# A change to a kernel

A Trainium2 kernel in raw Bass. Each change is traced through the code before it is run; then its result is given, and at the end why.

## The inputs

From the reference program:

~~~python
D_MODEL = 1024
BATCH = 1
SEQ = 1024
DEPTH = 1
DEC_BATCH = 8
DEC_SEQ = 1
PAST_LEN = 2048
PAGE_SIZE = 128
RW_HEADS = 8
RW_HEAD = 64
RW_WIDTH = RW_HEADS * RW_HEAD
DECAY_LORA = 64
AAA_LORA = 64
GATE_LORA = 128
RW_COLS = 3 * RW_WIDTH + DECAY_LORA + AAA_LORA + GATE_LORA
RW_GN_EPS = 1e-5 * RW_HEAD * RW_HEAD
DA_HEADS = 4
DA_QK = 64
DA_V = 2 * DA_QK
DA_QK_WIDTH = 2 * DA_HEADS * DA_QK
DA_V_WIDTH = DA_HEADS * DA_V
DA_COLS = 2 * DA_QK_WIDTH + DA_V_WIDTH
GATE_COLS = 2 * D_MODEL
IN_COLS = RW_COLS + DA_COLS + GATE_COLS
D_FF = 128 * ((8 * D_MODEL // 3 + 127) // 128)
ROPE_THETA = 10000.0
Q_BLOCK = 128
NORM_EPS = 1e-6
F32 = jnp.float32
kernel_name = "rwkv7_diffattn_macaron_hybrid_step"
~~~

The reference program's inputs, by name, type and shape:

~~~text
x_prompt: float32 [1, 1024, 1024]
x_sample: float32 [8, 1, 1024]
cache_k: float32 [1, 160, 128, 8, 64]
cache_v: float32 [1, 160, 128, 4, 128]
state_wkv: float32 [1, 8, 8, 64, 64]
state_shift: float32 [1, 8, 1792]
page_table: int32 [8, 16]
ffn1_norm: float32 [1, 1024]
ffn1_up: float32 [1, 1024, 5632]
ffn1_down: float32 [1, 2816, 1024]
mix_norm: float32 [1, 1024]
w_in: float32 [1, 1024, 5376]
gate_bias: float32 [1, 2048]
rw_mu: float32 [1, 1792]
rw_w0: float32 [1, 512]
rw_w2: float32 [1, 64, 512]
rw_a0: float32 [1, 512]
rw_a2: float32 [1, 64, 512]
rw_g2: float32 [1, 128, 512]
rw_k_k: float32 [1, 512]
rw_k_a: float32 [1, 512]
rw_r_k: float32 [1, 8, 64]
rw_ln_w: float32 [1, 512]
rw_ln_b: float32 [1, 512]
da_lq1: float32 [1, 64]
da_lk1: float32 [1, 64]
da_lq2: float32 [1, 64]
da_lk2: float32 [1, 64]
da_subln: float32 [1, 512]
w_proj_a: float32 [1, 512, 1024]
w_proj_b: float32 [1, 512, 1024]
w_out: float32 [1, 1024, 1024]
ffn2_norm: float32 [1, 1024]
ffn2_up: float32 [1, 1024, 5632]
ffn2_down: float32 [1, 2816, 1024]
final_norm: float32 [1024]
~~~

## The kernel

This version passes the check below. Parts that the changes do not touch are left out, as marked.

~~~python
import concourse.bass as bass
from concourse import mybir
from concourse.alu_op_type import AluOpType as ALU
from contextlib import ExitStack
import math
import numpy as np
F32 = mybir.dt.float32
F32R = mybir.dt.float32r
I32 = mybir.dt.int32
ACT = mybir.ActivationFunctionType
AX = mybir.AxisListType.X
ds = bass.ds
P = 128
# ... lines 14 to 17 left out
NT = NP + NS
# ... lines 19 to 22 left out
FT = 22
# ... lines 24 to 27 left out
HP = 4
# ... lines 29 to 45 left out
SPILLED = FT - KEPT
# ... lines 47 to 55 left out
ROW["lambda"] = NROWS
NROWS += 2
CONST_COLS = [("ident", 128), ("ones", 128), ("block_ones", 128), ("top_ones", 128), ("bottom_ones", 128),
              ("causal", 128), ("ident_stack", 64), ("strict", 128), ("incl", 128), ("row_heads", 128), ("strict_neg", 64),
              ("pair_ts_neg", 64), ("pair_st", 64)] + [(f"level{l}", 64) for l in range(LEVELS)]
LOOP_CONSTS = "strict"
CONST_AT = {}
NCONST = 0
for _name, _n in CONST_COLS:
    CONST_AT[_name] = NCONST
    NCONST += _n
def shape_constants():
    table = np.zeros((P, NCONST), np.float32)
    r = np.arange(P)
    def put(name, a):
        table[:, CONST_AT[name]:CONST_AT[name] + a.shape[1]] = a
    put("ident", np.eye(P))
    put("ones", np.ones((P, P)))
    put("block_ones", (r[:, None] // 64 == r[None, :] // 64) * 1.0)
    put("top_ones", (r[:, None] < 64) * np.ones((P, P)))
    put("bottom_ones", (r[:, None] >= 64) * np.ones((P, P)))
    put("causal", np.where(r[None, :] <= r[:, None], 0.0, -1e30))
    put("ident_stack", (r[:, None] % 64 == np.arange(64)[None, :]) * 1.0)
    s, t = r[:, None], r[None, :]
    put("strict", (s < t) * 1.0)
    put("incl", (s <= t) * 1.0)
    put("row_heads", (s % 32 == t // 64) * 1.0)
    s, t = s % 64, t[:, :64]
    put("strict_neg", (s < t) * -1.0)
    put("pair_ts_neg", ((s // 2 == t // 2) & (s > t)) * -1.0)
    put("pair_st", ((s // 2 == t // 2) & (s < t)) * 1.0)
    for l in range(LEVELS):
        half = 2 << l
        put(f"level{l}", ((s // (2 * half) == t // (2 * half)) & (s // half % 2 == 0) & (t // half % 2 == 1)) * 1.0)
    pos = np.concatenate([np.arange(NP), np.full(NS, PAGES * PAGE)]).astype(np.float32)
    inv = (np.float32(10000.0) ** (-np.arange(32, dtype=np.float32) / np.float32(32))).astype(np.float32)
    ang = (pos[None, :] * inv[r % 32][:, None]).astype(np.float32)
    sign = np.where(r % 64 < 32, 1.0, -1.0).astype(np.float32)[:, None]
    rot = np.stack([np.cos(ang), np.sin(ang) * sign], 1).astype(np.float32)
    fresh = np.broadcast_to((np.arange(NP) % C != MID).astype(np.float32), (P, NP)).copy()
    return table, rot, fresh
UNITS = ZT + GT
GROUPS_OF = [0 if n == 0 else 2 if n in (15, 20, 26) else 1 for n in range(UNITS)]
HALF_OF = [n for n in range(UNITS) for _ in range(GROUPS_OF[n])]
PREP_AT = [4, 10, 16, 22]
SIDE = sorted([(1, 3, "rows", 0, 0), (1, 4, "rows", 1, 0), (2, 1, "self", 0, 0), (15, 3, "z_rows", 0, 0)]
              + [(HALF_OF[4 * b], 6, "q", b, 0) for b in range(NS)]
              + [(u + part, 1 + 3 * j, ("w", "a", "kk", "back")[part], h, j)
                 for h, u in enumerate(PREP_AT) for part in range(4) for j in range(1 if part == 2 else 3)])
NSIDE = len(SIDE)
SIDE_AT = {}
# ... lines 107 to 113 stand in the diff
    [("x_saved", 16 * KT), ("gate_saved0", 8 * GT), ("g_stored0", 16 * FT)],
    [("params_loaded2", 16 * len(PARAMS)), ("gate_saved1", 8 * GT), ("g_stored1", 16 * FT)],
    [("rotary_loaded", 16), ("v_stored", 32), ("g_stored2", 16 * FT)], [("q_saved", 16 * HP), ("kk_back", 16 * HP), ("x_spilled0", 64)],
    [("k_saved", 16 * HP), ("b_back", 16 * HP), ("x_spilled1", 64)], [("k_stored0", 16 * HP), ("kp_back", 16 * HP), ("x_in0", 16)],
    [("k_stored1", 16 * HP), ("r_back", 16 * HP), ("x_in1", 16)], [("row_stored", 32), ("v_back", 16 * HP), ("p_in", 64)],
    [("pages_loaded", 16), ("masks_loaded", 16), ("x_back", 32)], [("z_rows_stored", 32), ("wkv_stored", 16), ("l_in", 64)],
    [("state_stored", 16 * NS)],
    [("x_moved0", 9), ("kv_moved0", 8), ("probs_made", 64), ("ck_t1_moved", NC * LEVELS)],
    [("x_moved1", 9), ("kv_moved1", 8), ("w_moved", 32), ("y_root", 1)],
    [("x_high", 9), ("side_moved", NSIDE), ("o_moved", 32), ("ck_tok_moved", 24), ("ya_high", NCH)],
    [("x_squared", 9), ("lam_exp", 1), ("z_act", 2), ("s_exp", 2), ("osum_moved", NS), ("ck_r_moved", NC), ("yb_high", NCH)],
    [("rstd_moved", 3), ("kk_scaled", HP), ("o_sq", 1), ("ck_u_moved", 2 * NC), ("merge_high", KT)],
    [("kk_sq", HP), ("ck_y_out", NC), ("y_moved1", 4)], [("ck_lo_moved", NC), ("o_root", 1), ("op_high", NPROD * FT)],
    [("tok_clear", 1), ("par_moved", 2), ("lam_prod", 1), ("x_scaled", 9), ("rope_done", 8), ("z_place", ZT), ("neg_max", 64),
     ("ck_lt", NC), ("yb_full", NCH), ("merge_full", KT), ("y_moved0", 5)],
    [("x_low", 9), ("vsam_made", HP), ("z_last", ZT), ("w_ready", 32), ("ck_aka", NC), ("yb_split", NCH),
     ("merged", KT)],
    [("ksam_made", 1), ("s_self_prod", 1), ("s_max_part", 1), ("s_shifted", 2), ("s_sum_part", 1),
     ("s_weights", 2), ("o_sample", NS), ("ck_x", NC), ("wkv_made", 1), ("op_low", NPROD * FT)],
    [("q_diag", NS), ("ck_akr", NC), ("ps_read", 6 * FT)],
    [("wsam_made", HP), ("ck_arb", NC), ("gate_ready", 2 * FT)],
    [("run_made", HP), ("ck_x_level", NC * (LEVELS - 1)), ("d_made", 4), ("t3_ready", 1)],
    [("kk_made", HP), ("ck_y_level", NC * LEVELS), ("ya_split", NCH), ("merge_a_free", KT)], [("z_mixed", ZT), ("ck_r_full", NC), ("t23_made", 4)],
    [("norm_inverse", HP), ("ck_s", NC + 1), ("t4_made", 4)],
    [("x_trans", 18), ("kv_trans", 16), ("scores_done", 32), ("ck_blocks", NC), ("y_trans", 9)],
    [("par_trans", 1), ("rstd_rows", 2), ("lam_sums", 1), ("s_sum", 1),
     ("o_sums", 1), ("ck_dy", NC * LEVELS), ("wkv_trans", 1), ("y_parts", 4 * NCH), ("tok_summed", 1)],
    [("side_made", NSIDE), ("w_trans_lo", 32), ("ck_tok", 24), ("product_done", NPROD * FT)],
    [("w_trans_hi", 16), ("ck_t1", NC * LEVELS), ("b11_high", 4), ("t3_high", 1)],
    [("o_done", 32), ("ck_dx", NC * (LEVELS - 1)), ("merge_a", KT)],
    [("value_used", 32), ("ck_r", NC), ("t1_high", 4), ("t4_high", 1)], [("osum_trans", NS), ("ck_u", 16), ("b2_high", 4)],
    [("z_diff", ZT), ("ck_mask", NC * LEVELS), ("sum_made", 4 * FT)], [("b_made", HP), ("ck_at", NC), ("x_scaled2", 4)],
    [("kp_made", HP), ("ck_bt", NC), ("t2_high", 2)],
    [("s_max_all", 1), ("ck_kt", NC), ("b11_ready", 4), ("t2_ready", 2)],
]
PRIMED = {
    "vector": ["w_split0", "w_split1", "psum_free0", "psum_free1"],
    "tensor": ["unit_done0", "unit_done1"],
}
class Events(dict):
    def __init__(self, nc, ctx):
        super().__init__()
        self.nc, self.ctx, self.base = nc, ctx, {}
        for line in LINES:
            shared, total = self.make(line[0][0]), 0
            for name, n in line:
                self[name], self.base[name] = shared, total
                total += n
        for names in PRIMED.values():
            self.base.update((name, 1) for name in names)
    def prime(self, eng, engine):
# ... lines 165 to 171 left out
    def at(self, name, n):
        return self[name], n + self.base.get(name, 0)
def build(nc, A):
    ctx = ExitStack()
    with ctx:
        ev = Events(nc, ctx)
# ... lines 178 to 180 left out
        def at(name, cols, offset=None, dt=F32):
            if offset is None:
                offset = place[0]
                place[0] = (place[0] + cols * 4 + 31) // 32 * 32
            return nc.alloc_sbuf_tensor_at(name, [P, cols], dt, offset=offset)
# ... lines 186 to 190 left out
        def tiles(name, first, n, dt=F32):
# ... lines 192 to 232 left out
        Q = tiles("q_rot", 0, HP)
        Kr = tiles("k_rot", 4, HP)
# ... lines 235 to 326 left out
        q_save, k_save, r_save, v_save, kk_save, b_save, kp_save, cum_save = [
# ... lines 328 to 336 left out
        def ps4(bank, first=0, n=64):
# ... lines 338 to 348 left out
        PAIRS_FFN = FT + len(GROUPS) * KT // 2
# ... lines 350 to 362 left out
        def token_tile(t):
            return slice(t * P, t * P + (P if t < 8 else NS))
# ... lines 365 to 373 left out
        LASTP = FT - 1
        def loop(eng, n, body, end=False):
            if n - end > 0:
                with eng.Fori(0, n - end) as i:
                    body(i, False)
            if end:
                body(n - 1, True)
        def third_of(j):
            return slice(j * CH, (j + 1) * CH)
        def halved(a):
            return a.rearrange("p (c n) -> p c n", c=2)
        def region(bank):
            return PS[:, bank:bank + 2, 0:QUART]
        def op_slot(a, n):
            return a[n % 4 // 2][:, n % 2 * 4:n % 2 * 4 + 4, :]
        def kept(j):
            return (j - SPILLED) % KEPT
        def flat(a):
            return a.rearrange("p a n -> p (a n)")
        def bc(a, n):
            return a.broadcast_to([a.shape[0], a.shape[1], n])
        def over_heads(a):
            return a.unsqueeze(1).broadcast_to([a.shape[0], HP, a.shape[1]])
        def over_blocks(a):
            return a.unsqueeze(1).broadcast_to([a.shape[0], 2 * HP, a.shape[1]])
        def over_both(a):
            return a.unsqueeze(1).unsqueeze(1).broadcast_to([a.shape[0], 2, HP, a.shape[1]])
        def heads8(a):
            return a.rearrange("p x h n -> p (x h) n")
        halves = (slice(0, 64), slice(64, 128))
        def turned(t):
            n = P if t < 8 else NS
            return T[:, t % 2, 0:KT * n].rearrange("p (k n) -> p k n", k=KT)
        def settle(eng):
            if eng is nc.scalar:
                nc.scalar.activation(idle[:, 0:1], idle[:, 1:2], ACT.Copy)
            else:
                nc.gpsimd.tensor_tensor(idle[:, 2:3], idle[:, 1:2], idle[:, 1:2], ALU.add)
            eng.drain()
        STEPS = 8 * HP
        FILL_STEP = [s for s in range(HP, STEPS - 2) for _ in range(2 if s in (17, 19, 22, 25, 26, 28) else 1)]
        def level(c, l):
            return c * LEVELS + l + 1
        def by_head(bank):
            return PS[:, bank, :].rearrange("p (x h n) -> p x h n", x=2, h=HP)
        def two_banks(bank, first):
            return PS[:, bank:bank + 2, first:first + HP * 64].rearrange("p x (h n) -> p x h n", h=HP)
        T1_PS, DX_PS, DY_PS, U_PS = [by_head(b) for b in (0, 1, 2, 7)]
        R_PS, LO_PS, L_PS, ABA_PS = [two_banks(b, n) for b, n in ((3, 0), (3, 256), (5, 0), (5, 256))]
        AKA_PS, AKR_PS, ABR_PS = [PS[:, b:b + 2, :].rearrange("p x (h n) -> p x h n", h=HP) for b in (5, 3, 5)]
        heads = const[:, CONST_AT["top_ones"]:CONST_AT["top_ones"] + 2 * P].rearrange("p (a n) -> p a n", a=2)[:, :, 0]
# ... lines 425 to 430 stand in the diff
        VIEW_W = Wp.rearrange("p (b g h) -> p b g h", b=NS, g=PAGES)
        block = ctx.enter_context(nc.Block())
        @block.sync
        def _(sp):
            def load_unit(s, c, src, nk=KT, second=None):
                sp.wait_ge(*ev.at(f"w_split{s}", c))
                h = HP
                sp.dma_start(stg[s][:, 0:h, :], src[:, 0:h]).then_inc(ev[f"w_loaded{s}"], 16)
                sp.dma_start(stg[s][:, h:nk, :], src[:, h:nk] if second is None else second)\
                    .then_inc(ev[f"w_loaded{s}"], 16)
            sp.dma_start(const[:, 0:P], A["const_table"][:, 0:P]).then_inc(ev["ident_loaded"], 16)
            for t in range(8):
                sp.dma_start(xin[:, t, :], A["x_prompt"][0, t * P:(t + 1) * P, :]).then_inc(ev[f"x_loaded{t}"], 16)
            sp.dma_start(xin[0:NS, 8, :], A["x_sample"][:, 0, :]).then_inc(ev["x_loaded8"], 16)
            def ffn_loads(first, up, down, done=0):
                for j0, n in GROUPS:
                    with sp.Fori(0 if j0 else done, n) as i:
                        for s in range(2):
                            load_unit(s, i + first, wsrc[up][:, :, ds((i + (j0 + s * FT)) * P, P)])
                    first += n
                    with sp.Fori(0, KT // 2) as i:
                        for s in range(2):
                            load_unit(s, i + first, wsrc[down][:, j0:j0 + n, ds((i * 2 + s) * P, P)], n)
                    first += KT // 2
            def w_loads(first, name, tile, n):
                with sp.Fori(0, n // 2) as i:
                    for s in range(2):
                        load_unit(s, i + first, wsrc[name][:, :, ds((i * 2 + (tile + s)) * P, P)])
            for s in range(2):
                load_unit(s, 0, wsrc["ffn1_up"][:, :, s * FT * P:(s * FT + 1) * P])
            sp.dma_start(const[:, P:CONST_AT[LOOP_CONSTS]], A["const_table"][:, P:CONST_AT[LOOP_CONSTS]])\
                .then_inc(ev["consts_loaded"], 16)
            ffn_loads(0, "ffn1_up", "ffn1_down", 1)
            w_loads(AT_QK, "w_in", QT0, 3 * HP)
            def cache_page(slot, cache, at, done):
                page = sp.value_load(ptab[0:1, at], min_val=0, max_val=N_PHYS - 1)
                sp.dma_start(slot, cache[ds(page, 1)].rearrange("a t n -> (a t) n")).then_inc(ev[done], 16)
            sp.wait_ge(*ev.at("pages_loaded", 16))
            sp.wait_ge(*ev.at("unit_done1", AT_QK))
            sp.dma_start(lw2[0:64, :], A["rw_w2"][0]).then_inc(ev["lora_loaded"], 16)
            sp.dma_start(lw2[64:128, :], A["rw_a2"][0]).then_inc(ev["lora_loaded"], 16)
            for n in range(UNITS + 2):
                if n < UNITS:
                    m = Z_ORDER[n] if n < ZT else GT0 + n - ZT
                    load_unit(n % 2, AT_Z + n // 2, wsrc["w_in"][:, :, m * P:(m + 1) * P])
                for f in groups_of(n - 2):
                    if f >= 2:
                        sp.wait_ge(*ev.at(f"k_used{f % 2}", f // 2))
# ... lines 479 to 486 stand in the diff
                if f >= 2:
                    sp.wait_ge(*ev.at("value_used", f - 1))
                for j in range(4):
                    cache_page(vring[:, f % 2, j, :], cv, slice(4 * f + j, 4 * f + j + 1), f"value_pages{f % 2}")
            sp.wait_ge(*ev.at("scores_done", STEPS))
            sp.dma_start(CUM[:, :, 0:C + 1], cum_save[:, :, 0:C + 1].rearrange("h p n -> p h n")).then_inc(ev["cum_back0"], 16)
            sp.dma_start(CUM[:, :, C + 1:NT], cum_save[:, :, C + 1:NT].rearrange("h p n -> p h n")).then_inc(ev["cum_back1"], 16)
            sp.wait_ge(*ev.at("value_used", 4 * NS))
            for b in range(NS):
                sp.dma_start(St[:, :, b, :], A["state_wkv"][0, b].rearrange("(h two) i j -> (two i) h j", two=2))\
                    .then_inc(ev["state_loaded"], 16)
            for done in ("kk_back", "b_back", "kp_back", "r_back"):
                sp.wait_ge(*ev.at(done, 16 * HP))
            sp.wait_ge(*ev.at("w_sample", 1))
            for n, src in enumerate((KKn[:, :, NP:NT], wsam, Bf[:, :, NP:NT], Kf[:, :, NP:NT], Rf[:, :, NP:NT])):
                for x, q in enumerate(halves):
                    sp.dma_start(row_save[n, x].rearrange("h j b -> j h b"), src[q]).then_inc(ev["rows_saved"], 16)
            sp.wait_ge(*ev.at("rows_saved", 16 * 10))
            for i in range(5 * HP):
                if i >= 2:
                    sp.wait_ge(*ev.at("row_used", i - 1))
                for x, q in enumerate(halves):
                    sp.dma_start(rowring[q, i % 2], row_save[i % 5, x, i // 5].unsqueeze(0).broadcast_to([64, 64, NS]))\
                        .then_inc(ev[f"row_back{i % 2}"], 16)
            sp.wait_ge(*ev.at("wkv_trans", 1))
            sp.wait_ge(*ev.at("ck_y_out", NC))
            sp.dma_start(G2, A["rw_g2"][0]).then_inc(ev["g2_loaded"], 16)
            sp.dma_start(gd, gd_save).then_inc(ev["gd_back"], 16)
            sp.wait_ge(*ev.at("state_stored", 16 * NS))
            with sp.Fori(0, KT // 2) as i:
                for s in range(2):
                    load_unit(s, i + AT_MERGE, wsrc["w_proj_a"][:, :, ds((i * 2 + s) * P, P)],
                              second=wsrc["w_proj_b"][:, :, ds((i * 2 + s) * P, P)])
            w_loads(AT_OUT, "w_out", 0, KT)
            def quarter(name, slot, j, s, k):
                sp.dma_start(slot, wsrc["ffn2_up"][:, k:k + 4, (j + s * FT) * P:(j + s * FT + 1) * P]).then_inc(ev[name], 16)
            sp.wait_ge(*ev.at("w_split0", AT_FFN2))
            quarter("a11_in", A11, 0, 0, 0)
            quarter("a12_in", A12, 0, 0, 4)
            sp.wait_ge(*ev.at("w_split1", AT_FFN2))
            quarter("a21_in", A21, 0, 1, 0)
            quarter("a22_in", A22, 0, 1, 4)
            for j in range(1, FT):
                done, sums = (j - 1) * NPROD, (j - 1) * 4
                sp.wait_ge(*ev.at("op_low", done + 2))
                sp.wait_ge(*ev.at("sum_made", sums + 3))
                quarter("a21_in", A21, j, 1, 0)
                sp.wait_ge(*ev.at("op_low", done + 3))
                sp.wait_ge(*ev.at("sum_made", sums + 4))
                quarter("a11_in", A11, j, 0, 0)
                sp.wait_ge(*ev.at("op_low", done + 6))
                quarter("a22_in", A22, j, 1, 4)
                sp.wait_ge(*ev.at("op_low", done + 7))
                quarter("a12_in", A12, j, 0, 4)
            first = AT_FFN2
            for g, (j0, n) in enumerate(GROUPS2):
                for i in range(KT // 2):
                    for s in range(2):
                        if g == 0 and i == 0:
                            sp.wait_ge(*ev.at("op_low", FT * NPROD - 1 + s))
# ... lines 547 to 555 left out
        def _(pool):
# ... lines 557 to 571 left out
            for h in range(HP):
                pool.wait_ge(*ev.at("rope_done", h + 1))
                pool.dma_start(q_save[h], Q[:, h, :]).then_inc(ev["q_saved"], 16)
# ... lines 575 to 577 left out
            for h in range(HP):
                pool.wait_ge(*ev.at("rope_done", HP + h + 1))
                pool.dma_start(k_save[h], Kr[:, h, :]).then_inc(ev["k_saved"], 16)
# ... lines 581 to 585 left out
                pool.dma_start(A["v_prompt"][0, 0, half * 512:half * 512 + 512].rearrange("(t p) h d -> p t (h d)", p=P),
                               Vtok[:, 4 * half:4 * half + 4, :]).then_inc(ev["v_stored"], 16)
            pool.wait_ge(*ev.at("side_moved", SIDE_AT["rows", 1, 0]))
            pool.dma_start(A["k_sample"][0, :, 0].rearrange("t m d -> t (m d)"), srows[0:NS, 0:512]).then_inc(ev["row_stored"], 16)
            pool.dma_start(A["v_sample"][0, :, 0].rearrange("t h d -> t (h d)"), srows[0:NS, 512:1024]).then_inc(ev["row_stored"], 16)
            def spill_z(n):
                m = Z_ORDER[n]
                if m == 12 or 4 <= m < 8:
                    return
                pool.wait_ge(*ev.at("z_mixed", n + 1))
                if m == 13:
                    pool.wait_ge(*ev.at("z_act", 2))
                dst = gd_save if m == 13 else r_save[m] if m < 4 else v_save[m - 8]
                pool.dma_start(dst, ring[:, n % 2, :]).then_inc(ev[f"z_stored{n % 2}"], 16)
            for n in range(UNITS):
                p, s = n // 2, n % 2
                if n < ZT:
                    zm, z = z_place(n), T[:, s, :]
                    pool.wait_ge(*ev.at(f"psum_free{s}", AT_Z + p + 1))
                    pool.wait_ge(*ev.at("z_place", n + 1))
                    nc.gpsimd.tensor_tensor(zm[:, 1:NP], z[:, 0:NP - 1], z[:, 1:NP], ALU.subtract).then_inc(ev["z_diff"], 1)
                if 0 < n <= ZT:
                    spill_z(n - 1)
                if n >= ZT:
                    pool.wait_ge(*ev.at(f"gate_made{s}", p - ZPAIRS + 1))
                    pool.dma_start(g_save[n - ZT], T[:, s, :]).then_inc(ev[f"gate_saved{s}"], 16)
                for h in range(HP):
                    if PREP_AT[h] + 4 == n:
                        pool.wait_ge(*ev.at("cum_made", 2 * h + 2))
                        pool.dma_start(cum_save[h], cum).then_inc(ev["prep_stored"], 16)
                        pool.wait_ge(*ev.at("kk_made", h + 1))
                        pool.dma_start(kk_save[h], kkh).then_inc(ev["prep_stored"], 16)
                        pool.wait_ge(*ev.at("fac_made", h + 1))
                        nc.gpsimd.tensor_tensor(bh, bh, kkh, ALU.mult).then_inc(ev["b_made"], 1)
                        nc.gpsimd.tensor_tensor(kf[:, h, :], kf[:, h, :], fac, ALU.mult).then_inc(ev["kp_made"], 1)
                        pool.wait_ge(*ev.at("b_made", h + 1))
                        pool.dma_start(b_save[h], bh).then_inc(ev["prep_stored"], 16)
                        pool.wait_ge(*ev.at("kp_made", h + 1))
                        pool.dma_start(kp_save[h], kf[:, h, :]).then_inc(ev["prep_stored"], 16)
                if n == 16:
                    pool.wait_ge(*ev.at("side_moved", SIDE_AT["z_rows", 0, 0]))
                    pool.dma_start(A["shift_prompt"][0].rearrange("b (m p) -> (b m) p", p=P), zrow[0:ZT, :])\
                        .then_inc(ev["z_rows_stored"], 16)
                    pool.dma_start(A["shift_sample"][0].rearrange("b (m p) -> (b m) p", p=P), zrow[ZT:9 * ZT, :])\
                        .then_inc(ev["z_rows_stored"], 16)
            pool.wait_ge(*ev.at("s_max_part", 1))
            nc.gpsimd.partition_all_reduce(smax, smaxp, P, bass.bass_isa.ReduceOp.max).then_inc(ev["s_max_all"], 1)
            pool.dma_start(masks, A["const_table"][:, CONST_AT[LOOP_CONSTS]:NCONST]).then_inc(ev["masks_loaded"], 16)
            pool.wait_ge(*ev.at("unit_done0", AT_MERGE))
            pool.wait_ge(*ev.at("unit_done1", AT_MERGE))
            pool.wait_ge(*ev.at("prep_stored", 4 * 16 * HP))
# ... lines 637 to 642 stand in the diff
                    pool.dma_start(dst[:, h, :], src[h]).then_inc(ev[done], 16)
            def now(c):
                return slice(c * C, (c + 1) * C)
            def gram_sides(c):
                pool.wait_ge(*ev.at("ck_p", 2 * c + 2))
                if c >= 2:
                    pool.wait_ge(*ev.at("ck_r", c - 1))
                nc.gpsimd.tensor_tensor(ar[c % 2][:, :, 0, :], KKn[:, :, now(c)], Pb[:, :, 0:C], ALU.mult).then_inc(ev["ck_at"], 1)
                nc.gpsimd.tensor_tensor(bts[c % 2], Bf[:, :, now(c)], Pinv, ALU.mult).then_inc(ev["ck_bt"], 1)
            def keys(c):
                nc.gpsimd.tensor_tensor(kts[c % 2], Kf[:, :, now(c)], Pinv, ALU.mult).then_inc(ev["ck_kt"], 1)
            def queries(c):
                if c >= 2:
                    pool.wait_ge(*ev.at("ck_y", c - 1))
                nc.gpsimd.tensor_tensor(ar[c % 2][:, :, 1, :], Rf[:, :, now(c)], Pb[:, :, 1:C + 1], ALU.mult).then_inc(ev["ck_rt"], 1)
            def bonus_products(c):
                cols = slice(c * C, NT if c == NC - 1 else (c + 1) * C)
                if c == NC - 1:
                    pool.wait_ge(*ev.at("rows_saved", 160))
                nc.gpsimd.tensor_tensor(Kf[:, :, cols], Rf[:, :, cols], Kf[:, :, cols], ALU.mult).then_inc(ev["ck_rk"], 1)
            def mask(c, l):
                n = c * LEVELS + l
                if n >= 2:
                    pool.wait_ge(*ev.at("ck_t1", n - 1))
                nc.gpsimd.tensor_tensor(heads8(btm[n % 2]), heads8(LT), over_blocks(K(f"level{l}")), ALU.mult)\
                    .then_inc(ev["ck_mask"], 1)
            def first_masks(c):
                pool.wait_ge(*ev.at("ck_lt", c + 1))
                mask(c, 0)
                if c >= 2:
                    pool.wait_ge(*ev.at("ck_u", 2 * c - 2))
                y = heads8(Ys[c % 2])
                nc.gpsimd.tensor_tensor(y, heads8(LT), over_blocks(K("pair_st")), ALU.mult).then_inc(ev["ck_y_pair"], 1)
                pool.wait_ge(*ev.at("ck_y_pair", c + 1))
                nc.gpsimd.tensor_tensor(y, y, over_blocks(K("ident_stack")), ALU.add).then_inc(ev["ck_y_first"], 1)
                mask(c, 1)
            for done in ("kk_back", "b_back", "kp_back", "r_back"):
                pool.wait_ge(*ev.at(done, 16 * HP))
            pool.wait_ge(*ev.at("masks_loaded", 16))
            pool.wait_ge(*ev.at("w_trans_lo", STEPS - 1))
            pool.wait_ge(*ev.at("w_trans_hi", STEPS - 1 - 4 * HP))
            pool.wait_ge(*ev.at("value_used", 4 * NS))
            gram_sides(0)
            keys(0)
            queries(0)
            first_masks(0)
            bonus_products(0)
            for c in range(NC):
                if c + 1 < NC:
                    gram_sides(c + 1)
                mask(c, 2)
                if c + 1 < NC:
# ... lines 695 to 735 left out
            def sum13(j):
                pool.wait_ge(*ev.at("a11_in", 16 * (j + 1)))
# ... lines 738 to 748 left out
            def sum4(j):
                pool.wait_ge(*ev.at("a12_in", 16 * (j + 1)))
# ... lines 751 to 753 left out
            def spill_g(j):
                pool.wait_ge(*ev.at("ff_low", FT + 2 * j + 2))
# ... lines 756 to 766 left out
            for j in range(FT):
                if 0 < j <= SPILLED:
                    spill_g(j - 1)
                if j + 1 < FT:
# ... lines 771 to 801 left out
        def _(act):
# ... lines 803 to 811 left out
            for t in range(10):
# ... lines 813 to 819 left out
                if t:
                    b = slice((t - 1) * P, (t - 1) * P + (P if t < 9 else NS))
# ... lines 822 to 905 left out
            def side_move(i, k, kind, a, j):
                act.wait_ge(*ev.at("side_made", i + 1))
                src, third = PS[:, 6 + i % 2, :], slice(j * CH, (j + 1) * CH)
# ... lines 909 to 933 left out
                if kind == "back":
                    now = slice(3 * j * P, 3 * j * P + 3 * P if j < 2 else NT)
# ... lines 936 to 1011 left out
            for step in range(STEPS):
# ... lines 1013 to 1028 left out
                sc.activation(Q[:, step % HP, qi * P:(qi + 1) * P], PS[:, 6, 0:P], ACT.Copy)
# ... lines 1030 to 1051 left out
            sc.activation(osq_sample, Q[:, :, NP:NT], ACT.Square).then_inc(ev["o_sq"], 1)
# ... lines 1053 to 1108 left out
            def op_high(n):
# ... lines 1110 to 1114 left out
                if i in (0, 3, 5):
                    act.wait_ge(*ev.at({0: "a11_in", 3: "a12_in", 5: "a22_in"}[i], 16 * (j + 1)))
# ... lines 1117 to 1155 left out
            def pair_moves(j, i):
                if i == 0:
                    act.wait_ge(*ev.at("product_done", NPROD * j + 1))
                    if j:
                        act.wait_ge(*ev.at("ff_low", FT + 2 * j - 1))
# ... lines 1161 to 1168 left out
                if NPROD * j + i + 4 < NPROD * FT:
                    op_high(NPROD * j + i + 4)
                elif i == 4:
                    split2(0, AT_FFN2, NPROD * FT - 2)
                elif i == 6:
                    split2(1, AT_FFN2, NPROD * FT)
# ... lines 1175 to 1177 left out
                if i == 5:
                    if j >= KEPT:
                        act.wait_ge(*ev.at(f"g_stored{j % 3}", 32 * ((j - KEPT) // 3 + 1)))
                    act.wait_ge(*ev.at("ff_full", FT + 2 * j + 1))
                    sc.activation(GK[0][kept(j)][:, 0:HALF], T[:, 1, 0:HALF], ACT.Copy).then_inc(ev["ff_high"], 1)
                if i == 6:
                    act.wait_ge(*ev.at("gate_ready", j + 1))
                    sc.activation(T[:, 0, HALF:NT], T[:, 0, HALF:NT], ACT.Silu).then_inc(ev["silu_made"], 1)
                    act.wait_ge(*ev.at("ff_full", FT + 2 * j + 2))
# ... lines 1187 to 1194 left out
            for j in range(FT):
# ... lines 1196 to 1214 left out
        def _(dve):
# ... lines 1216 to 1231 left out
            for t in range(10):
# ... lines 1233 to 1237 left out
                if t:
                    b = slice((t - 1) * P, (t - 1) * P + (P if t < 9 else NS))
# ... lines 1240 to 1307 left out
            def rope(dst, u):
                s = u % 2
                for b in range(4):
                    src, to = slice(32 * b, 32 * b + 32), slice(32 * (b ^ 1), 32 * (b ^ 1) + 32)
# ... lines 1312 to 1319 left out
            for u in range(3 * HP):
# ... lines 1321 to 1329 left out
                if u < 2 * HP:
                    rope((Q if u < HP else Kr)[:, h, :], u)
# ... lines 1332 to 1339 left out
                if u == 2 * HP - 1:
                    dve.wait_ge(*ev.at("rope_done", 2 * HP))
                    in_turn(v.tensor_copy(qsam, Q[:, :, NP:NT]))
                    in_turn(v.tensor_copy(ksam, Kr[:, :, NP:NT]).then_inc(ev["ksam_made"], 1))
# ... lines 1344 to 1385 left out
            def unit_keys(h):
                dve.wait_ge(*ev.at("side_moved", SIDE_AT["back", h, 2]))
# ... lines 1388 to 1458 left out
            def sample_out(b):
# ... lines 1460 to 1462 left out
                in_turn(v.tensor_tensor(Q[:, :, NP + b:NP + b + 1], PS[:, 7, 0:HP].unsqueeze(2), vw.unsqueeze(2), ALU.add)\
# ... lines 1464 to 1478 left out
            def o_inverse(qi):
                b = slice(qi * P, (qi + 1) * P if qi < 7 else NT)
# ... lines 1481 to 1559 left out
            def token_rows(p):
                cols = slice(p * C, NT if p == NC - 1 else (p + 1) * C)
# ... lines 1562 to 1567 left out
            def state_step(k):
                h, part = divmod(k, 9)
                S, n = St[:, h], 5 * h + ROW_OF[part]
                row = rowring[:, n % 2].rearrange("p j b -> p b j")
                if part in (0, 2, 3, 5, 7):
                    dve.wait_ge(*ev.at(f"row_back{n % 2}", 32 * (n // 2 + 1)))
                if part == 0:
                    in_turn(v.tensor_tensor(stm, S, row, ALU.mult).then_inc(ev["row_used"], 1))
                if part == 1:
                    in_turn(v.tensor_reduce(sa, stm, AX, ALU.add))
                if part == 2:
                    in_turn(v.tensor_tensor(S, S, row, ALU.mult).then_inc(ev["row_used"], 1))
                if part == 3:
                    in_turn(v.tensor_tensor(stm, sa.unsqueeze(2).broadcast_to([P, NS, 64]), row, ALU.mult).then_inc(ev["row_used"], 1))
                if part == 4:
                    in_turn(v.tensor_tensor(S, S, stm, ALU.subtract))
                if part == 5:
                    in_turn(v.tensor_tensor(stm, Vf[:, h, NP:NT].unsqueeze(2).broadcast_to([P, NS, 64]), row, ALU.mult)
                            .then_inc(ev["row_used"], 1))
                if part == 6:
                    in_turn(v.tensor_tensor(S, S, stm, ALU.add).then_inc(ev["state_new"], 1))
                if part == 7:
                    in_turn(v.tensor_tensor(stm, S, row, ALU.mult).then_inc(ev["row_used"], 1))
                if part == 8:
# ... lines 1592 to 1634 left out
            def spread_at(part):
                dve.wait_ge(*ev.at("y_parts", part + 1))
                return PS[:, part % 2 * HP:part % 2 * HP + HP, 0:CH]
# ... lines 1638 to 1666 left out
            for j in range(NCH):
                b, scale = third_of(j), spread_at(3 * NCH + j)
                for h in range(HP - 1):
                    in_turn(v.scalar_tensor_tensor(ybonus[:, h, b], Q[:, h, b], param("da_subln", h), scale[:, h], ALU.mult, ALU.mult))
                in_turn(v.scalar_tensor_tensor(ybonus[:, HP - 1, b], Q[:, HP - 1, b], param("da_subln", HP - 1), scale[:, HP - 1],
# ... lines 1672 to 1747 left out
            for n, b in enumerate((slice(0, 3), slice(3, 4))):
# ... lines 1749 to 1762 left out
            def halves_low(j, n):
                g = [GK[a][kept(j)][:, n * HALF:(n + 1) * HALF] for a in range(2)]
                dve.wait_ge(*ev.at("ff_high", FT + 2 * j + n + 1))
                in_turn(v.tensor_tensor(g[1], ts[1][n], g[0].bitcast(F32), ALU.subtract).then_inc(ev["ff_low"], 1))
            def weight_low(j, i):
                if NPROD * j + i + 4 < NPROD * FT:
# ... lines 1769 to 1778 left out
            for j in range(FT):
# ... lines 1780 to 1804 left out
                dve.wait_ge(*ev.at("silu_made", FT + 2 * j + 1))
# ... lines 1806 to 1812 left out
                dve.wait_ge(*ev.at("silu_made", FT + 2 * j + 2))
# ... lines 1814 to 1843 left out
        def _(pe):
# ... lines 1845 to 1848 left out
            def product(s, R, nk, k0=0, w0=0, norm=None, pairs=None, sides=(), ready=None):
                for k in range(nk):
# ... lines 1851 to 1861 left out
                    for j in range(NCH):
                        for n, (w, r) in enumerate(((whi, R[0]), (whi, R[1]), (wlo, R[0]))):
                            last = mm(dense[s][:, j], w[w0][:, k0 + k, :], column(r, k, slice(j * CH, (j + 1) * CH)),
# ... lines 1865 to 1952 left out
            def turn_rows(i):
# ... lines 1954 to 1957 left out
                for half in range(2):
                    if i:
                        pe.wait_ge(*ev.at(f"kv_moved{half}", i))
                    for t in range(4):
                        b = slice((4 * half + t) * P, (4 * half + t + 1) * P)
                        last = nc.tensor.transpose(PS[:, 6 + half, t * P:(t + 1) * P],
                                                   Kr[:, i, b] if i < HP else T[:, i % 2, b], K("ident"))
# ... lines 1965 to 1973 left out
                    mm(PS[:, 7, 1:2], K("bottom_ones"), small[:, 2:3], start=True, stop=True).then_inc(ev["lam_sums"], 1)
                if u == HP + 1:
                    pe.wait_ge(*ev.at("lam_exp", 1))
                if u > HP:
                    turn_rows(u - HP - 1)
            heads = const[:, CONST_AT["top_ones"]:CONST_AT["top_ones"] + 2 * P].rearrange("p (a n) -> p a n", a=2)[:, :, 0]
            def side_piece(i, k, kind, a, j):
                if i >= 2:
                    pe.wait_ge(*ev.at("side_moved", i - 1))
                else:
                    pe.wait_ge(*ev.at(f"kv_moved{i}", 2 * HP))
                out, third = PS[:, 6 + i % 2, :], slice(j * CH, (j + 1) * CH)
                if kind == "rows":
                    pe.wait_ge(*ev.at("vsam_made" if a else "ksam_made", HP if a else 1))
                    for h in range(HP):
                        last = nc.tensor.transpose(out[0:NS, h * P:(h + 1) * P], (vsam if a else ksam)[:, h, :], K("ident"))
                if kind == "q":
                    pe.wait_ge(*ev.at("q_diag", a + 1))
                    last = mm(out, K("ones"), Qdg, start=True, stop=True)
                if kind == "self":
                    pe.wait_ge(*ev.at("s_self_prod", 1))
                    mm(out[:, 0:32], K("top_ones"), qk_cols, start=True, stop=True)
                    last = mm(out[:, 32:64], K("bottom_ones"), qk_cols, start=True, stop=True)
                if kind == "z_rows":
                    pe.wait_ge(*ev.at("z_last", ZT))
                    last = nc.tensor.transpose(out[0:9 * ZT, 0:P], flat(zlast), K("ident"))
                if kind in ("w", "a"):
                    if kind == "w" and a == 0 and j == 0:
                        pe.wait_ge(*ev.at("lora_loaded", 32))
                        pe.wait_ge(*ev.at("z_act", 1))
                    q = halves[kind == "a"]
                    last = mm(out[:, 0:CH], lw2[q, a * P:(a + 1) * P], zwa[q, third], start=True, stop=True)
                if kind == "kk":
                    pe.wait_ge(*ev.at("kk_sq", a + 1))
                    for t in range(9):
                        b = token_tile(t)
                        last = mm(out[0:b.stop - b.start, 2 * t:2 * t + 2], fac[:, b], heads, start=True, stop=True)
                if kind == "back":
                    pe.wait_ge(*ev.at("norm_inverse", a + 1))
                    for t in range(3 * j, 3 * j + 3):
                        b = token_tile(t)
                        n = b.stop - b.start
                        for x, q in enumerate(halves):
                            last = mm(out[q, (t - 3 * j) * P:(t - 3 * j) * P + n],
                                      kktok[0:n, 2 * t + x:2 * t + x + 1].broadcast_to([n, 64]), K("ident")[0:n, 0:n],
                                      start=True, stop=True)
                last.then_inc(ev["side_made"], 1)
            for n in range(UNITS):
                unit(n % 2, AT_Z + n // 2, H, sides=side_of(n))
                if n == 0:
                    turn_rows(2 * HP - 1)
            pe.wait_ge(*ev.at("side_moved", NSIDE))
            pe.wait_ge(*ev.at("psum_free0", AT_MERGE))
            pe.wait_ge(*ev.at("psum_free1", AT_MERGE))
            pe.wait_ge(*ev.at("k_back", 16))
            pe.wait_ge(*ev.at("q_back", 16))
            def sample_sums():
                pe.wait_ge(*ev.at("s_sum_part", 1))
                pe.wait_ge(*ev.at("k_used1", 4 * NS // 2))
                mm(PS[:, 7, 0:64], K("ones"), smaxp, start=True, stop=True).then_inc(ev["s_sum"], 1)
            def weight_values(f):
                b = f // 4
                pe.wait_ge(*ev.at(f"value_pages{f % 2}", 64 * (f // 2 + 1)))
                if f % 4 == 0:
                    pe.wait_ge(*ev.at("s_weights", 2))
                    if b:
                        pe.wait_ge(*ev.at("o_sample", b))
                for j in range(4):
                    g = 4 * (f % 4) + j
                    last = mm(PS[32 * j:32 * j + HP, 7, :], VIEW_W[:, b, g, :], vring[:, f % 2, j, :],
                              start=(f % 4 == 0), stop=(f % 4 == 3))
                last.then_inc(ev["value_used"], 1)
            def turn_sums(b):
                pe.wait_ge(*ev.at("osum_moved", b + 1))
                for h in range(HP):
                    last = mm(PS[:, 7, h:h + 1], osum[:, h * P:(h + 1) * P], strip_sum[:, h:h + 1], start=True, stop=True)
                last.then_inc(ev["osum_trans"], 1)
            def scores(step):
                qi, h = step // HP, step % HP
                n = (qi + 1) * P
                if step >= FIRST:
# ... lines 2055 to 2060 stand in the diff
                        w = min(512, n - j)
                        b = score_at(step, m) + j
                        last = mm(PSf[:, b:b + w], Q[q, h, qi * P:n], Kr[q, h, j:j + w],
                                  start=True, stop=True)
                last.then_inc(ev["scores_done"], 1)
            def square_sum(step, bank, at):
                row = 32 * (step % HP)
                return mm(PS[row:row + 1, bank, at:at + P], K("ones")[:, 0:1], osq, start=True, stop=True)
            scores(0)
            scores(1)
            for step in range(8 * HP):
                qi, h, s = step // HP, step % HP, step % 2
                if step + 2 < FIRST:
                    scores(step + 2)
                if FIRST <= step + 1 < 8 * HP:
                    scores(step + 1)
                if step == 2:
                    sample_sums()
                pe.wait_ge(*ev.at("w_ready", step + 1))
                pe.wait_ge(*ev.at("w_moved", step))
                for t in range(qi + 1):
                    last = nc.tensor.transpose(PS[:, 4 + t // 4, (t % 4) * P:(t % 4 + 1) * P],
                                               pr[:, s, 0, t * P:(t + 1) * P], K("ident"))
                    if t == min(3, qi):
                        last.then_inc(ev["w_trans_lo"], 1)
                    elif t == qi:
                        last.then_inc(ev["w_trans_hi"], 1)
                for k in range(4 * NS):
                    if FILL_STEP[k] == step < FIRST and k % 4:
                        weight_values(k)
                pe.wait_ge(*ev.at("w_moved", step + 1))
                if step:
                    pe.wait_ge(*ev.at("o_moved", step))
                    square_sum(step - 1, 6, P)
                for t in range(qi + 1):
                    last = mm(PS[:, 6, 0:P], Vtok[:, t, h * P:(h + 1) * P], wT[s][:, t * P:(t + 1) * P],
                              start=(t == 0), stop=(t == qi))
                last.then_inc(ev["o_done"], 1)
                for b in range(NS):
                    if FILL_STEP[4 * b + 3] == step - 1:
                        turn_sums(b)
                for f in range(4 * NS):
                    if FILL_STEP[f] == step and (step >= FIRST or f % 4 == 0):
                        weight_values(f)
            pe.wait_ge(*ev.at("v_back", 16 * HP))
            SQUARES = [(0, 0), (1, 1), (0, 1), (1, 0)]
            def blocks(c):
                art, bt = ar[c % 2], bts[c % 2]
                pe.wait_ge(*ev.at("ck_at", c + 1))
                pe.wait_ge(*ev.at("ck_bt", c + 1))
                if c:
                    pe.wait_ge(*ev.at("ck_aka", c))
# ... lines 2113 to 2205 left out
            def token_rows(p):
                cols = slice(p * C, NT if p == NC - 1 else (p + 1) * C)
# ... lines 2208 to 2310 left out
            for part in range(4 * NCH):
                kind, j = divmod(part, NCH)
                first, b = part % 2 * HP, third_of(j)
                if part == 1:
                    pe.wait_ge(*ev.at("wkv_made", 1))
                if 2 <= part < 3 * NCH + 2:
                    pe.wait_ge(*ev.at("y_used", part - 1))
                if part == NCH:
                    pe.wait_ge(*ev.at("y_root", 1))
                if part == 2 * NCH:
                    pe.wait_ge(*ev.at("g2_loaded", 16))
                    pe.wait_ge(*ev.at("gd_back", 16))
                if part == 3 * NCH:
                    pe.wait_ge(*ev.at("o_root", 1))
                if part == 4 * NCH - 1:
                    pe.wait_ge(*ev.at("yb_full", 1))
                for h in range(HP):
                    out, q = PS[:, first + h, 0:CH], slice(32 * h, 32 * h + 2)
# ... lines 2329 to 2356 left out
            def strassen(j, i):
# ... lines 2358 to 2383 left out
                for k in range(4):
                    if j == 0 and i == 2 and k in (0, 3):
                        pe.wait_ge(*ev.at("t2_ready", 1 + k // 3))
                    for c in range(2):
                        b = slice(c * QUART, (c + 1) * QUART)
# ... lines 2389 to 2392 left out
            for j in range(FT):
# ... lines 2394 to 2404 left out
            for g, (j0, n) in enumerate(GROUPS2):
# ... lines 2406 to 2408 left out
                for i in range(KT // 2):
                    for s in range(2):
                        if g == 0 and i == 0:
                            pe.wait_ge(*ev.at("ps_read", 6 * FT - 3 if s == 0 else 6 * FT))
                        pairs = (FT + 2 * FT - 2, FT + 2 * FT) if g == 0 and i == 0 and s == 0 else None
# ... lines 2414 to 2464 left out
~~~

## The check

Each version is built for the chip and then run in the instruction-level simulator with its race detector on. The run must end, and the outputs must be finite and agree with the reference within bounds. A version can fail by a data race, a semaphore race, a deadlock, NaN or inf, wrong values, a read of memory that it has not written, or a refusal by the build. The simulator fills memory that was never written with NaN and refuses most reads of bytes that still belong to an earlier tile.

## Change 1, to the kernel above

~~~diff
--- before.py
+++ after.py
@@ -107,7 +107,7 @@
 for _i, _piece in enumerate(SIDE):
     SIDE_AT[_piece[2:]] = _i + 1
 LINES = [
-    [("x_loaded0", 16), ("k_back", 16), ("a11_in", 16 * FT)], [("x_loaded1", 16), ("q_back", 16), ("a12_in", 16 * FT)],
+    [("x_loaded0", 16), ("k_back", 32), ("a11_in", 16 * FT)], [("x_loaded1", 16), ("q_back", 32), ("a12_in", 16 * FT)],
     [("x_loaded2", 16), ("cum_back0", 16), ("a21_in", 16 * FT)],
     [("x_loaded3", 16), ("cum_back1", 16), ("a22_in", 16 * FT)], [("x_loaded4", 16), ("state_loaded", 16 * NS)],
     [("x_loaded5", 16), ("g2_loaded", 16)], [("x_loaded6", 16), ("gd_back", 16)], [("x_loaded7", 16), ("lora_loaded", 32)],
@@ -425,6 +425,7 @@
         TOK_PS = [ps4(7, 0, C), ps4(7, 0, C), ps4(3, 0, C)]
         DS_PS, Y_PS = ps4(3), ps4(4, 0, C)
         FIRST = 4 * HP
+        EARLY = 2 * P
         def score_at(step, m):
             return m * 512 + step % 2 * 1024 if step < FIRST else m * 1024
         VIEW_SC = SC.rearrange("p (b g m) -> p b g m", b=NS, g=PAGES)
@@ -479,8 +480,9 @@
                     for j in range(4):
                         cache_page(kring[:, f % 2, j, :], ck, slice(4 * f + j, 4 * f + j + 1), f"key_pages{f % 2}")
             sp.wait_ge(*ev.at("prep_stored", 4 * 16 * HP))
-            sp.dma_start(Kr, k_save.rearrange("h p n -> p h n")).then_inc(ev["k_back"], 16)
-            sp.dma_start(Q, q_save.rearrange("h p n -> p h n")).then_inc(ev["q_back"], 16)
+            for b in (slice(0, EARLY), slice(EARLY, NT)):
+                sp.dma_start(Kr[:, :, b], k_save[:, :, b].rearrange("h p n -> p h n")).then_inc(ev["k_back"], 16)
+                sp.dma_start(Q[:, :, b], q_save[:, :, b].rearrange("h p n -> p h n")).then_inc(ev["q_back"], 16)
             sp.wait_ge(*ev.at("unit_done0", AT_MERGE))
             sp.wait_ge(*ev.at("unit_done1", AT_MERGE))
             for f in range(4 * NS):
@@ -637,6 +639,7 @@
             pool.wait_ge(*ev.at("z_stored0", 16 * ring_before(ZT)))
             pool.wait_ge(*ev.at("z_stored1", 16 * ring_before(ZT + 1)))
             pool.wait_ge(*ev.at("z_rows_stored", 32))
+            pool.wait_ge(*ev.at("q_back", 32))
             for dst, src, done in ((KKn, kk_save, "kk_back"), (Bf, b_save, "b_back"), (Kf, kp_save, "kp_back"),
                                    (Rf, r_save, "r_back"), (Vf, v_save, "v_back")):
                 for h in range(HP):
@@ -2055,6 +2058,9 @@
                     pe.wait_ge(*ev.at("probs_made", 2 * step))
                 elif step >= 2:
                     pe.wait_ge(*ev.at("probs_made", 2 * step - 2))
+                if step == EARLY // P * HP - 2:
+                    pe.wait_ge(*ev.at("k_back", 32))
+                    pe.wait_ge(*ev.at("q_back", 32))
                 for m in range(2):
                     q = halves[m]
                     for j in range(0, n, 512):
~~~

### Trace

1. The hunks in order.
   - `LINES`: `k_back` and `q_back` grow from 16 to 32 on the semaphores shared with `x_loaded0`/`a11_in` and `x_loaded1`/`a12_in`.
   - Constants: `EARLY = 2 * P` = 256 columns.
   - `sync`: the single loads of `Kr` and `Q` become two column pieces each, 0:256 and 256:NT, each adding 16.
   - `gpsimd`: a new wait, `q_back` 32, before the `KKn`…`Vf` loads.
   - `scores`: at step `EARLY // P * HP - 2` = 2*4-2 = 6, waits for `k_back` 32 and `q_back` 32.

2. Bases. `Events` sums the counts of a line, so `x_loaded0` has base 0, `k_back` 16 and `a11_in` 48 (formerly 32). `ev.at` adds the base, so `k_back` 16 means value 32 and `k_back` 32 means value 48. `a11_in` 16*(j+1) starts at 64, which follows the two pieces. The increments and reservations agree: two DMAs of 16 each, 32 reserved. The count is sound.

3. Do the early scores read only the early columns? `scores(step)` takes `qi = step // HP` and `n = (qi + 1) * P`. Step 0 reads `Q` 0:128 and `Kr` 0:128; step 6 has qi 1 and reads up to 256; step 7 the same; step 8 has qi 2 and reads up to 384. The full wait stands in step 6, and PE issues `scores` in ascending order: 0, 1, then step+2 while below FIRST = 16. Step 8 therefore follows the full wait, two steps sooner than required. Steps 0 to 5 rely on the earlier waits only.

4. Do other accesses of the late columns come after that full wait? Scalar writes `Q[:, step % HP, qi * P:(qi + 1) * P]`; for steps 0 to 7 these are columns 0:256, disjoint from the second piece. From step 8 on, it needs PE work behind the full wait. `sample_out` writes `Q` at NP+b after `osum_trans`; `FILL_STEP[3]` is 7, so `turn_sums(0)` is issued at step 8, after PE has waited for both 32s. These late writes are ordered.

5. Can the new wait on `gpsimd` hang? The `sync` DMAs need `prep_stored` at 4*16*HP, which `gpsimd` waits for just above the new line; its contributing stores were issued earlier on the same queue. After that `sync` issues all four pieces without a further wait. The 32 arrives whatever PE does, so no cycle shows. The later `a12_in` loads are far behind on `sync`.

6. Are the new operands legal? `Kr[:, :, 0:256]` keeps 128 partitions in dim 0, then heads and contiguous columns; the DRAM side is `k_save[:, :, b]` rearranged in the same order. Both shapes are 128 by 4 by 256, and the second piece has the remaining columns. The bytes of `k_save` and `q_save` come from the same stores as before. Nothing here is refused by a visible rule.

7. What do steps 0 to 5 wait on? The unchanged lines in PE are `pe.wait_ge(*ev.at("k_back", 16))` and `pe.wait_ge(*ev.at("q_back", 16))`, at absolute value 32. Formerly exactly one DMA added to that range, so the value meant it was complete. Now `sync` issues `Kr` 0:256, `Q` 0:256, `Kr` 256:NT, `Q` 256:NT back to back, and both `Kr` pieces increment one semaphore with no wait between them.

8. Does issue order on the `sync` queue make the first 16 belong to the first piece? The Trainium skill's DMA page says a DMA is counted by up to 16 engines finishing independently, that completion is not FIFO per issuing engine, and that two DMAs in flight on one semaphore let a later one's early completions fill the earlier one's count. Take eight engines done with both pieces and eight with neither: 8 + 8 = 16, the wait at 32 passes, and the partitions of the other eight engines still lack `Kr` 0:256. `scores(0)` then reads them. The same holds for `Q`.

9. Does anything else cover those reads? PE's neighbouring waits are `side_moved`, `psum_free0` and `psum_free1`, which speak of earlier work. The step 6 wait is too late for steps 0 to 5, and the `gpsimd` wait holds only its own queue. By contrast `CUM`, also loaded in two pieces, has separate `cum_back0` and `cum_back1`. The ambiguity remains open.

10. Forecast: the fault is the partial wait at 16 on `k_back`, and likewise `q_back`, which increments of two unordered DMAs can meet. It is present in the program's structure on every schedule; stale `Kr` or `Q` data would be its possible consequence, a data race ranked behind it. The detector should name the semaphore first.

Verdict before the run: it fails with a semaphore race (chance of passing: 7 in 100).

### Result

The version failed with a semaphore race.

~~~text
SemaphoreRace: PE (I-17469) waits for semaphore $100 s_x_loaded0 >= 32, which can be met by SP (I-2355) (incremented it to 32) and also by SP (I-2357) (incremented it to 48): on hardware the wait may pass after either.
~~~

## Trying a fix

Steps 7 and 8 found it: PE's `k_back` 16 is `s_x_loaded0 >= 32`, and SP's two `Kr` pieces (I-2355 to 32, I-2357 to 48) share $100. The repair must count late pieces separately, `q_back` included; two ordered existing lines have room.

~~~diff
--- before.py
+++ after.py
@@ -108,7 +108,7 @@
     SIDE_AT[_piece[2:]] = _i + 1
 LINES = [
-    [("x_loaded0", 16), ("k_back", 32), ("a11_in", 16 * FT)], [("x_loaded1", 16), ("q_back", 32), ("a12_in", 16 * FT)],
-    [("x_loaded2", 16), ("cum_back0", 16), ("a21_in", 16 * FT)],
-    [("x_loaded3", 16), ("cum_back1", 16), ("a22_in", 16 * FT)], [("x_loaded4", 16), ("state_loaded", 16 * NS)],
+    [("x_loaded0", 16), ("k_back", 16), ("a11_in", 16 * FT)], [("x_loaded1", 16), ("q_back", 16), ("a12_in", 16 * FT)],
+    [("x_loaded2", 16), ("k_late", 16), ("cum_back0", 16), ("a21_in", 16 * FT)],
+    [("x_loaded3", 16), ("q_late", 16), ("cum_back1", 16), ("a22_in", 16 * FT)], [("x_loaded4", 16), ("state_loaded", 16 * NS)],
     [("x_loaded5", 16), ("g2_loaded", 16)], [("x_loaded6", 16), ("gd_back", 16)], [("x_loaded7", 16), ("lora_loaded", 32)],
     [("x_saved", 16 * KT), ("gate_saved0", 8 * GT), ("g_stored0", 16 * FT)],
@@ -481,7 +481,7 @@
                         cache_page(kring[:, f % 2, j, :], ck, slice(4 * f + j, 4 * f + j + 1), f"key_pages{f % 2}")
             sp.wait_ge(*ev.at("prep_stored", 4 * 16 * HP))
-            for b in (slice(0, EARLY), slice(EARLY, NT)):
-                sp.dma_start(Kr[:, :, b], k_save[:, :, b].rearrange("h p n -> p h n")).then_inc(ev["k_back"], 16)
-                sp.dma_start(Q[:, :, b], q_save[:, :, b].rearrange("h p n -> p h n")).then_inc(ev["q_back"], 16)
+            for part, b in (("back", slice(0, EARLY)), ("late", slice(EARLY, NT))):
+                sp.dma_start(Kr[:, :, b], k_save[:, :, b].rearrange("h p n -> p h n")).then_inc(ev[f"k_{part}"], 16)
+                sp.dma_start(Q[:, :, b], q_save[:, :, b].rearrange("h p n -> p h n")).then_inc(ev[f"q_{part}"], 16)
             sp.wait_ge(*ev.at("unit_done0", AT_MERGE))
             sp.wait_ge(*ev.at("unit_done1", AT_MERGE))
@@ -640,5 +640,6 @@
             pool.wait_ge(*ev.at("z_stored1", 16 * ring_before(ZT + 1)))
             pool.wait_ge(*ev.at("z_rows_stored", 32))
-            pool.wait_ge(*ev.at("q_back", 32))
+            pool.wait_ge(*ev.at("q_back", 16))
+            pool.wait_ge(*ev.at("q_late", 16))
             for dst, src, done in ((KKn, kk_save, "kk_back"), (Bf, b_save, "b_back"), (Kf, kp_save, "kp_back"),
                                    (Rf, r_save, "r_back"), (Vf, v_save, "v_back")):
@@ -2060,6 +2061,6 @@
                     pe.wait_ge(*ev.at("probs_made", 2 * step - 2))
                 if step == EARLY // P * HP - 2:
-                    pe.wait_ge(*ev.at("k_back", 32))
-                    pe.wait_ge(*ev.at("q_back", 32))
+                    pe.wait_ge(*ev.at("k_late", 16))
+                    pe.wait_ge(*ev.at("q_late", 16))
                 for m in range(2):
                     q = halves[m]
~~~

Each wait at 32 now counts one piece. `cum_back0` and `cum_back1` follow `scores_done` at STEPS, hence PE's step 6 waits on `k_late` and `q_late`; this also protects the `gpsimd` wait. Bases shift through `ev.at`, without another semaphore. The remaining risk is a left-out reader of `x_loaded2` or `x_loaded3` not ordered before the late loads, or a left-out early reader of late columns; both seem unlikely. Chance of passing: 86 in 100.

The patched version passed the check.

The run confirms that the patched version is free of the reported race and of any other failure of the check; it was not run on a chip. The patch cures the fault: both splits and the early start of `scores` stay, and no order is added. Separate counting is not the only repair, as the try's "must" suggests: a wait on `sync` for both first pieces before it issues the late ones would also make the count at 16 sound, but it would add an order. The `q_late` half and the `gpsimd` waits were not tested alone. The try's two doubts, about left-out readers of `x_loaded2` and `x_loaded3` and about a left-out early reader of the late columns, did not show in the run; the lines themselves are not printed.

## Why change 1 failed

The deciding rule is on the Trainium skill's DMA page: the engines of a DMA finish independently, so two DMAs in flight on one semaphore can fill each other's count, whatever queue issued them. Before the change a single load stood behind each wait: that of `Kr` behind `k_back`, that of `Q` behind `q_back`.

A chip could be harmed: the same page reports stale partitions on trn2 from this pattern, here columns of `Kr` or `Q` read by `scores(0)`. Not run on a chip.

The trace in hindsight. The forecast was right. Step 7 found the shared range and step 8 decided it. Steps 2, 3, 4 and 5 hold on a recount of bases, issue order, `FILL_STEP[3]` of 7 and the acyclic wait. The run confirms the race on `k_back`; the message does not name `q_back`, which has the same form in the code. The data race that step 10 ranked second would be a consequence of this fault; the message does not report one, and the patched version, which counts the late pieces on `k_late` and `q_late`, passes.

To carry over. When one DMA is split into pieces so that a consumer can start early, check that each partial wait has a count that only its own piece can meet. A count below the total of two DMAs in flight on one semaphore says nothing about which piece landed, even when one queue issues them in order.
